# A change to a kernel

A Trainium2 kernel in raw Bass. Each change is traced through the code before it is run; then its result is given, and at the end why.

## The inputs

From the reference program:

~~~python
D_MODEL = 1024
BATCH = 1
SEQ = 256
DEPTH = 2
CTX_LEN = 256
GRID_W = 64
MLA_HEADS = 8
MLA_NOPE = 64
MLA_ROPE = 32
MLA_V = 64
MLA_QK = MLA_NOPE + MLA_ROPE
Q_LORA = 768
KV_LORA = 256
NA_HEADS = 8
NA_DIM = 64
NA_KH = 8
NA_KW = 16
D_FF = 4 * D_MODEL
N_BRANCH = 2
ROPE_BASE = 10000.0
ROPE_PAIRS = MLA_ROPE // 4
EPS = 1e-6
Q_BLOCK = 128
OFF_CQ = N_BRANCH * D_MODEL
OFF_CKV = OFF_CQ + Q_LORA
OFF_KR = OFF_CKV + KV_LORA
OFF_NA = OFF_KR + MLA_ROPE
IN_COLS = OFF_NA + 3 * NA_HEADS * NA_DIM
N_MEM = 256
GROUP_WIDTH = 512
D_MIX = 4 * GROUP_WIDTH
NORM_EPS = 1e-6
RET_HEADS = 4
RET_HEAD_DIM = 128
RET_CHUNK = 128
SSD_HEADS = 8
SSD_HEAD_DIM = 64
SSD_GROUPS = 2
SSD_STATE = 128
SSD_CONV = 4
SSD_CHUNK = 128
SSD_BC = SSD_GROUPS * SSD_STATE
SSD_CONV_DIM = GROUP_WIDTH + 2 * SSD_BC
SSD_NORM_GROUP = GROUP_WIDTH // SSD_GROUPS
DT_MIN = 1e-3
DT_MAX = 1e-1
A_INIT_MIN = 1.0
A_INIT_MAX = 16.0
SB_HEADS = 4
SB_HEAD_DIM = 128
SB_BLOCK = 128
MEM_HEADS = 4
MEM_HEAD_DIM = 128
def setup_inputs(seed=0):
    out = dict(first_inputs(seed))
    for name, value in second_inputs(seed + 1).items():
        if name != "x":
            out[name + "_2"] = value
    return out
def setup_inputs(seed=0):
    import zlib
    import numpy as np
    out = dict(_drawn_inputs(seed))
    spreads = {}
    factors = {'g_qa': 8.0,
     'g_mla_q': 8.0,
     'g_mla_k': 8.0,
     'g_na_q': 8.0,
     'g_na_k': 8.0,
     'rpb': 8.0,
     'pre_norm_g_2': 2.781,
     'post_norm_g_2': 4.782,
     'conv_b_2': 4.294,
     'd_skip_2': 200.0,
     'ssd_norm_g_2': 18.338,
     'mem_norm_g_2': 8.0}
    for name, (base, spread) in spreads.items():
        noise = np.random.default_rng([zlib.crc32(name.encode()), seed]).standard_normal(out[name].shape)
        drawn = base * np.exp(spread * noise) if base else spread * noise
        out[name] = jnp.asarray(drawn.astype(out[name].dtype))
    for name, factor in factors.items():
        out[name] = (out[name] * factor).astype(out[name].dtype)
    return out
~~~

## The kernel

This version passes the check below. Parts that the changes do not touch are left out, as marked.

~~~python
from contextlib import ExitStack
import numpy as np
import concourse.bass as bass
from concourse import mybir
F32 = mybir.dt.float32
ALU = mybir.AluOpType
ACT = mybir.ActivationFunctionType
AXX = mybir.AxisListType.X
P = 128
D, L, T, TC = 1024, 2, 256, 256
KT = D // P
TT = T + TC
QL, KVL, NH, NOPE, ROPE, VD = 768, 256, 8, 64, 32, 64
# ... lines 14 to 16 left out
EPS = 1e-6
# ... lines 18 to 20 left out
GRID, KW, KH = 64, 16, 8
NEG = -1e30
AHEAD = 3
VALUES_AT = (1, 4, 5)
QUAD = (0, 2, 1, 3)
LINE = 128
HALF = 8
TURN_BANKS, VALUE_BANKS, GATE_BANKS = (0, 1, 2, 3, 4), (5,), (6, 7)
LATE_BANKS = (0, 1, 2, 3, 4, 5)
QUERY_BANKS, LATENT_BANKS, QUERY_TILES = (1, 4), (2,), (None, (0,), (3,), (5,), (6,), (7,))
FILL_FROM, FILL_STEPS = (34, 18), (4, 2)
GATES = [4, 5, 6, 7, 0, 1, 2, 3] + list(range(8, 16))
ADA = 24
FIRST = 8
# ... lines 35 to 38 left out
GROUP = 3
# ... lines 40 to 44 left out
SMALL, SMALL_RAW, SMALL_HI = 1024, 6, 4
# ... lines 46 to 53 left out
def weight_entries():
    out = []
    late = [2 * FIRST]
    def add(key, src, l, k0, nk, cols):
        out.append((key, src, l, k0, nk, cols))
        if l == 0 and src != "w_ada":
            for _ in range(AFTER.get((key[0], *key[2:]), 0)):
                j = late[0]
                late[0] += 1
                add(("row", 0, j), "w_ada", 0, 0, KT, range(P * j, P * j + P))
    def halves(key, src, l, nk, cols):
        for a in range(2):
            add((*key, a), src, l, P * (nk // 2) * a, nk // 2, cols)
# ... lines 67 to 118 left out
    for l in range(L):
# ... lines 120 to 123 left out
        for n, i in enumerate(GATES):
            c0 = (O_RG, O_Z, O_SG, O_MG)[i // 4] + P * (i % 4)
            add(("gate", l, i), "w_in_2", l, 0, KT, range(c0, c0 + P))
            if n == 7:
                memory("memk", l, 3)
            if n == 13 and l == 0:
# ... lines 130 to 137 stand in the diff
            for i in range(3):
                memory("memk", l + 1, i)
            memory("memv", l + 1, 0)
    return out
def kind(key):
    return 1 if key[0] in SPLIT else 2 if key[0] in PLAIN2 else 3 if key[0] in SPLIT2 else None
def head_tile(gname, u):
    return (2 * (u // 4) + u % 2, u // 2 % 2) if gname[0] == "n" else divmod(u, 2)
def weight_chunks():
    chunks, place = [], {}
    for e in weight_entries():
        size = e[4] * len(e[5])
        if (not chunks or chunks[-1][1] + size > (SMALL if kind(e[0]) > 1 else SLOT)
# ... lines 151 to 156 left out
def ring_slots(chunks):
    out, small, held, big, pairs = [], {}, [], {}, {}
    for i, (entries, _) in enumerate(chunks):
# ... lines 160 to 165 left out
        elif new:
            small = {a: (-1, None if not i else big[a // 2][0]) for a in range(SMALL_RAW)}
            held = [pairs[0][0] if i else None] * SMALL_HI
            hi = -1
# ... lines 170 to 178 left out
        if kd == 3:
            hi = (hi + 1) % SMALL_HI
# ... lines 181 to 185 left out
def columns(sizes):
    at, out = 0, {}
# ... lines 188 to 191 left out
PARAMS, NPARAMS = columns([
# ... lines 193 to 199 left out
def program(nc, dram, numbers):
    chunks, place = weight_chunks()
    ctx = ExitStack()
    with ctx:
# ... lines 204 to 211 left out
        def signal(name, *key, by=1):
            s = sem(name)
            count[name] += by
            assert (name, *key) not in seen, (name, *key)
            seen[(name, *key)] = count[name]
            return s, by
        def event(name, *key):
            assert not numbers or (name, *key) in numbers, (name, *key)
            return sem(name), numbers.get((name, *key), 1)
        def buffers(ring_name, items):
            rings[ring_name], freed[ring_name] = items, [None] * len(items)
        def take(eng, ring_name, key, until, among=None):
            places = among or range(len(rings[ring_name]))
            s = places[turn.get((ring_name, among), 0) % len(places)]
            turn[ring_name, among] = turn.get((ring_name, among), 0) + 1
            if freed[ring_name][s] is not None:
                eng.wait_ge(*event(*freed[ring_name][s]))
            freed[ring_name][s] = until
            seen[("slot", ring_name, key)] = s
            return rings[ring_name][s]
# ... lines 232 to 235 left out
        def bank(key):
            return given("bank", key)
        buffers("bank", [ctx.enter_context(nc.psum_tensor(f"bank{i}", [P, 512], F32)) for i in range(BANKS)])
# ... lines 239 to 243 left out
        wide = sb("wide", [P, 16384 + 2 * HALF])
# ... lines 245 to 247 left out
        sq_all = sb("sq", [P, 4, TT])
# ... lines 249 to 255 left out
        par = sb("par", [P, NPARAMS])
# ... lines 257 to 272 left out
        probT = sb("probT", [P, 2, 4, T])
        stat = sb("stat", [P, 4, 4])
# ... lines 275 to 296 left out
        y2_hi = part("y2_hi", [P, 16, T], yT_at + 4 * HALF)
        probT_pair = [probT, nc.alloc_sbuf_tensor_at("probT1", [P, 2, 4, T], F32, offset=rs_at)]
        y2_lo = [part("y2_lo0", [P, KT, TT], x_at), part("y2_lo1", [P, KT, T], wide_at + 4 * (2048 + 2 * HALF))]
# ... lines 300 to 329 left out
        ident, ones, pair, eps, one = c("ident"), c("ones"), c("pair"), c("eps"), c("one")
        cq = lowrank[:, 0:3072].rearrange("p (k t) -> p k t", k=6)
        ckv = lowrank[:, 3072:4096].rearrange("p (k t) -> p k t", k=2)
        bias = lowrank[:, :].rearrange("p (q h k) -> p q h k", q=2, h=NH)
# ... lines 334 to 342 left out
        ada = wide[:, 0:16384].rearrange("p (j k c) -> p j k c", j=FIRST, k=KT)
        c_diag = lowrank[:, 0:2 * D]
        c_flat = c_rows[:, :, :].rearrange("p s k -> p (s k)")
        mv = wide[:, 12288:14336].rearrange("p (t e) -> p t e", t=4)
        nv = wide[:, 14336:16384].rearrange("p (t e) -> p t e", t=4)
        heads1 = {"mq": mq, "mk": mk, "nq": nq, "nk": nk, "cq": cq, "ckv": ckv}
        x2 = x[:, :, TC:TT]
        h2 = h[:, :, 0:T]
        mem = c_rows[:, :, :].rearrange("p s (k t) -> p (s k) t", t=T)
        memn = {"memn": x[:, :, 0:T], "memn_h": h[:, :, T:TT]}
        at = 2048 + 2 * HALF
        conv_in = wide[:, at:at + 8 * T].rearrange("p (i t) -> p i t", i=8)
        at += 8 * T
# ... lines 356 to 361 stand in the diff
        for name in ("rv", "sv", "memv", "xs"):
            vals2[name] = wide[:, at:at + 1024].rearrange("p (t e) -> p t e", t=2)
            at += 1024
        assert at <= 16384 + 2 * HALF
        gate = yT_all[:, HALF:HALF + KT * TT].rearrange("p (k t) -> p k t", t=T)
        yo = probT[:, :, :, :].rearrange("p a k t -> p (a k) t")
        du = prob_all[:, :, :].rearrange("p a t -> p (a t)")[:, 0:2 * W2].rearrange("p (a w) -> p a w", a=2)
        cbm = prob_all[:, :, :].rearrange("p a t -> p (a t)")[:, 2 * W2:4 * W2].rearrange("p (a w) -> p a w", a=2)
        rope_tmp = probT[:, 0, 0:2, :]
        work_all = probT[:, :, :, :].rearrange("p a k t -> p (a k t)")[:, 512:512 + 4 * W2]
        raw_all = probT[:, :, :, :].rearrange("p a k t -> p (a k t)")
        buffers("raw", [raw_all[:, TT * i:TT * i + TT] for i in range(4)])
        buffers("work", [work_all[:, W2 * i:W2 * i + W2] for i in range(4)])
        buffers("sb_abs", [cbm[:, i, :] for i in range(2)])
# ... lines 376 to 381 stand in the diff
            return y2_lo[0][:, k, 0:T] if k < 8 else y2_lo[1][:, k - 8, :]
        def c2(name):
            return con2[:, CONST2[name][0]:CONST2[name][1]]
# ... lines 385 to 423 left out
        def _(pe):
            used = {"chunk": -1, "open": set()}
            def next_bank(*key, until, among=None):
                return take(pe, "bank", key, until, among)
# ... lines 428 to 435 left out
            def split_weights(key):
                i, off, nk, w = place[key]
                piece = (i, half_of(key)) if slots[i][0] == 1 else (i,)
                if piece != used["chunk"]:
                    used["chunk"] = piece
                    pe.wait_ge(*event("w_lo", *piece))
                used["open"].add(piece)
                if slots[i][0] == 3:
                    both = small_hi[:, slots[i][3], :], small_lo[:, slots[i][1], :]
                else:
                    both = [w_parts[slots[i][3]][:, a, :] for a in range(2)]
                return [v[:, off:off + nk * w].rearrange("p (k w) -> p k w", k=nk) for v in both]
# ... lines 448 to 459 left out
            def full(ins, *key, more=False):
                ins.then_inc(*signal("psum_full", *key))
                for piece in used["open"]:
                    seen[("chunk_used", *piece)] = ("psum_full", *key)
                if not more:
                    used["open"] = set()
            def half_full(ins, *key):
                i = place[key][0]
                ins.then_inc(*signal("half_used", *key))
                seen[("chunk_used", i)] = ("half_used", *key)
                used["open"].discard((i,))
# ... lines 471 to 494 left out
            def half_tile(done, n, a, hi, lo, *key):
                ps = next_bank(*key, n, a, until=(done, *key[1:], n, a))
                full(split_linear(ps[:, 0:T], (*key, n), hi[:, :, cut[a]], lo[:, :, cut[a]], None), *key, n, a,
                     more=(a, n) != (1, KT - 1))
# ... lines 499 to 516 left out
            def nv_tile(l, i, t):
                ps = next_bank("nv", l, i, t, until=("v_copied", "nv", l, i, t))
                for a in range(2):
                    w = split_weights(("nv", l, i, a))
                    for k in range(4):
                        hi, lo = (v[:, 4 * a + k, P * t:P * t + P] for v in (h_hi1, h_lo1))
# ... lines 523 to 526 left out
            def split_values(name, l, lw, i):
                banks = [next_bank(name, l, i, t, until=("v_copied", name, l, i, t)) for t in range(2)]
                for a in range(2):
                    w = split_weights((name, lw, i, a))
                    for t in range(2):
                        for k in range(4):
                            hi, lo = (v[:, 4 * a + k, P * t:P * t + P] for v in (h2_hi, h2_lo))
# ... lines 534 to 598 left out
            def turn_modulation(l, j):
                ps = next_bank("adaT", l, j, until=("mod", l, j))
                row = given("tmp", ("ada", l, j))
# ... lines 602 to 628 left out
            for l in range(L):
# ... lines 630 to 634 left out
                banks = [next_bank("cq", l, i, until=(copied_by("cq", l), "cq", l, i)) for i in range(GROUP)]
# ... lines 636 to 706 left out
                for i in range(6):
                    g, part_of = divmod(i, 3)
                    by = ("q_added", l, 2 * g + 1) if part_of == 0 else ("roped", "mq", l, 4 * g + 2 * part_of - 1)
# ... lines 710 to 756 left out
                def gate_step(i):
# ... lines 758 to 763 left out
                    at = KT // FILL_STEPS[l]
# ... lines 765 to 775 left out
                banks = [next_bank("out", l, n, until=("x_attn", l, n)) for n in range(2)]
# ... lines 777 to 790 left out
                for g in range(NG):
                    if g == 0:
                        banks = [next_bank("ff1", l, n, until=("relu", l, n)) for n in range(2)]
# ... lines 794 to 837 left out
            for lw in range(L):
# ... lines 839 to 847 left out
                banks = [next_bank(name, l, i, until=(freed_by[name], name, l, i)) for name, i in PROJ2[0:2]]
# ... lines 849 to 924 left out
                def sb_tail(v):
                    pe.wait_ge(*event("sb_softplus", l, v))
                    ps = next_bank("sbT", l, v, until=("sb_tail", l, v), among=LATE_BANKS)
                    s = given("sq", ("sb", l, v))
# ... lines 929 to 931 left out
                def sb_value(hd):
# ... lines 933 to 935 left out
                    ps = next_bank("sbY", l, hd, until=("gated", l, 8 + hd), among=LATE_BANKS)
                    mm = causal_product(ps, vals2["sv"][:, :, P * hd:P * hd + P], given("work", ("sb_logit", l, hd)))
                    full(mm, "sbY", l, hd)
                def ret_mean(hd):
# ... lines 940 to 945 stand in the diff
                    ret_mean(hd)
                gate_tile(12)
                sb_tail(0)
                sb_tail(1)
# ... lines 950 to 955 stand in the diff
                if lw == 0:
                    memory_values(l, 0, 0, LATE_BANKS)
                sb_tail(2)
# ... lines 959 to 965 stand in the diff
                    hd, qt = divmod(u, 2)
                    pe.wait_ge(*event("copied2", "mq", l, hd))
                    pe.wait_ge(*event("copied2", "memk", l, hd))
                    return pe.matmul(ps[:, 0:T], heads2["mq"][:, hd, P * qt:P * qt + P], heads2["memk"][:, hd, :],
                                     start=True, stop=True)
                def mem_value(ps, hd):
                    for k in range(2):
                        pe.wait_ge(*event("v_copied", "memv", l, hd // 2, k))
                        mm = pe.matmul(ps[:, 0:T], vals2["memv"][:, k, P * hd:P * hd + P], probT[:, hd % 2, k, :],
                                       start=k == 0, stop=k == 1)
                    return mm
                def mem_gate(u):
                    if u in (1, 3):
                        gate_tile(14 + u // 2)
                    if u in (4, 7):
                        memory_values(l, 1, u // 7, LATE_BANKS)
                def output_half(ps, n, a):
                    w = split_weights(("out2", lw, n, a))
                    for k in range(8):
                        if n == 0:
                            pe.wait_ge(*event("y2_lo", l, 8 * a + k))
                        hi, lo = y2_hi[:, 8 * a + k, :], y2_rest(8 * a + k)
                        pe.matmul(ps[:, 0:T], w[0][:, k, :], hi, start=8 * a + k == 0, stop=False)
                        pe.matmul(ps[:, 0:T], w[0][:, k, :], lo, start=False, stop=False)
                        mm = pe.matmul(ps[:, 0:T], w[1][:, k, :], hi, start=False, stop=8 * a + k == 15)
                    if a == 0:
# ... lines 992 to 1000 stand in the diff
                        output_half(ps, n, 0)
                    output_half(ps, n, 1)
# ... lines 1003 to 1012 left out
        def _(sp):
            sp.dma_start(par[:, :], dram["par"]).then_inc(*signal("par_in", by=16))
            sp.dma_start(con[:, :], dram["con"]).then_inc(*signal("con_in", by=16))
            def first_chunk(j, after=None):
                if after is not None:
                    sp.wait_ge(*event(f"{'ada' if after in COLUMN_CHUNKS else 'rows'}_in{after}", after))
                name = f"ada_in{j}" if j in COLUMN_CHUNKS else f"rows_in{j}"
                sp.dma_start(ada[:, j, :, :], dram["ada"][j]).then_inc(*signal(name, j, by=16))
            def first_x(a, after):
                sp.wait_ge(*event(f"{'ada' if after in COLUMN_CHUNKS else 'rows'}_in{after}", after))
                half = slice(KT // 2 * a, KT // 2 * a + KT // 2)
                sp.dma_start(x[:, half, :], dram["x"][:, half, :]).then_inc(*signal(f"x_in{a}", by=16))
            at = [0]
            def weight_chunk(i):
                size = chunks[i][1]
                kd, slot, old, _, _ = slots[i]
                for j in old:
                    if slots[j][0] == 1:
                        sp.wait_ge(*event("w_lo", j, 1))
                    else:
                        sp.wait_ge(*event(*chunk_used(j)))
                to = small if kd > 1 else ring
                sp.dma_start(to[:, slot, 0:size], dram["w"][at[0]:at[0] + P * size].rearrange("(p s) -> p s", p=P)).then_inc(*signal(loaded(i), i, by=16))
                at[0] += P * size
# ... lines 1037 to 1044 left out
            for i in range(GROUP):
                weight_chunk(i)
            first_chunk(1, 3)
# ... lines 1048 to 1056 stand in the diff
                pool.wait_ge(*event("psum_full", "mv", l, 0, 3))
                pool.dma_start(bias[:, :, :, :], dram["bias"][l]).then_inc(*signal("bias_in", l, by=16))
                for b in range(ROWS, 48 if l == 0 else 0):
# ... lines 1060 to 1063 left out
                    pool.dma_start(prob_all[:, 2 * (b % 2):2 * (b % 2) + 2, :].rearrange("p a t -> p (a t)"),
                                   dram["rows0"][b - ROWS]).then_inc(*signal(f"rows0_in{b % 2}", b, by=16))
                for j in range(ADA if l == 0 else 0):
# ... lines 1067 to 1069 left out
                        pool.wait_ge(*event("row_used", 1, 2 * j - 3))
                    pool.dma_start(rows1[:, j % 2, :], dram["rows"][j]).then_inc(*signal(f"rows1_in{j % 2}", j, by=16))
            pool.wait_ge(*event("row_used", 1, 47))
# ... lines 1073 to 1078 stand in the diff
                r = take(act, "rs", (name, l), used)[0:rows, 0:w]
                act.wait_ge(*event("psum_full", "ss", name, l))
                act.activation(r, bank(("ss", name, l))[0:rows, 0:w], ACT.Ln, bias=eps[0:rows, :], scale=1.0 / n).then_inc(*signal("rs_log", name, l))
                act.wait_ge(*event("rs_log", name, l))
                act.activation(r, r, ACT.Exp, scale=-0.5).then_inc(*signal("rs", name, l))
            def square(name, l, k, n, src, rows=slice(0, P), kr=False):
# ... lines 1085 to 1087 left out
                s = take(act, "sq", (name, l, k), until)
# ... lines 1089 to 1091 left out
                act.activation(s[rows, 0:src.shape[-1]], src, ACT.Square).then_inc(*signal("squared", name, l, k))
            def half_square(name, l, k, a, done):
                s = take(act, "sq", (name, l, k), ("psum_full", "ss", name, l, 1)) if a == 0 else given("sq", (name, l, k))
                act.wait_ge(*event(*done, k, a))
                act.activation(s[:, cut[a]], x[:, k, cut[a]], ACT.Square).then_inc(*signal("squared", name, l, k, a))
            def half_rms(name, l, a, used):
                r = (take(act, "rs", (name, l), used) if a == 0 else given("rs", (name, l)))[:, cut[a]]
                act.wait_ge(*event("psum_full", "ss", name, l, a))
                act.activation(r, bank(("ss", name, l, a))[:, 0:T], ACT.Ln, bias=eps, scale=1.0 / D).then_inc(*signal("rs_log", name, l, a))
                act.wait_ge(*event("rs_log", name, l, a))
                act.activation(r, r, ACT.Exp, scale=-0.5).then_inc(*signal("rs", name, l, a))
# ... lines 1103 to 1112 left out
            def copy_values(name, l, i, t, dst, src_key):
                act.wait_ge(*event("psum_full", *src_key))
                act.activation(dst, bank(src_key)[:, 0:dst.shape[-1]], ACT.Copy).then_inc(*signal("v_copied", name, l, i, t))
            def modulation(l, j):
                row = take(act, "tmp", ("ada", l, j), ("psum_full", "adaT", l, j))
                act.wait_ge(*event("psum_full", "ada", l, j))
                act.activation(row[0:2, 0:256], bank(("ada", l, j))[0:2, 0:256], ACT.Copy).then_inc(*signal("ada_copied", l, j))
            def first_square(k):
                until = ("square_summed", "n1", 0, k) if k < 4 else ("square_used", "n1", 0, max(k, 5) - 1) if k < 6 else ("psum_full", "ss", "n1", 0)
                s = take(act, "sq", ("n1", 0, k), until)
                act.activation(s, x[:, k, :], ACT.Square).then_inc(*signal("squared", "n1", 0, k))
            def softmax(tiles, per, between=None, spare=None):
                for i in range(len(tiles) + AHEAD):
                    if i >= AHEAD:
# ... lines 1127 to 1135 left out
                        act.activation(probT_pair[(i - AHEAD) // 4 % 2 if per == 4 else 0][:, hd % 2, 0:w // P, P * qt:P * qt + P],
                                           bank((g, "T", v))[:, 0:w].rearrange("p (k q) -> p k q", q=P), ACT.Copy).then_inc(*signal("probT", g, v))
                    if i < len(tiles):
# ... lines 1139 to 1141 left out
                        act.activation(e[:, 0:w], bank((g, "S", u))[:, 0:w], ACT.Exp, bias=stat[:, u % 4, 0:1],
                                           accum_out=stat[:, u % 4, 1:2]).then_inc(*signal("exp", g, u))
# ... lines 1144 to 1163 left out
            def split_weights(key, ahead=2, later=0):
                pieces, end = splits_until(split_next["at"], key, ahead, later)
                for i, a in pieces:
                    if slots[i][0] == 1:
                        split_half(i, a)
                        continue
                    _, slot, _, pair, before = slots[i]
                    size = chunks[i][1]
                    act.wait_ge(*event(loaded(i), i))
                    for j in before:
                        for used in [chunk_used(j)] if slots[j][0] == 3 else [chunk_used(j, 0), chunk_used(j, 1)]:
                            act.wait_ge(*event(*used))
                    act.activation(small_hi[:, pair, 0:size], small[:, slot, 0:size], ACT.Copy).then_inc(*signal("w_hi", i))
                split_next["at"] = max(split_next["at"], end)
# ... lines 1178 to 1181 left out
            for l in range(L):
# ... lines 1183 to 1185 left out
                def high_n2(k, a):
# ... lines 1187 to 1189 left out
                    act.activation(h_hi2[l][:, k, cut[a]], given("raw", ("n2", l, k, a))[:, cut[a]], ACT.Identity,
                                   bias=mod(l, a)[:, 24 + k:25 + k]).then_inc(*signal("h_hi", "n2", l, k, a))
                def norm2():
                    rms("n2", l, D, P, cw, ("scaled", "n2", l, KT - 1))
                    for k in range(KT):
# ... lines 1195 to 1198 left out
                        for s in ((1, 0) if t0 == 0 else (0,)):
                            cols = slice((1 - s) * TC, (1 - s) * TC + TC)
                            ins = act.activation(h_hi2[l][:, k, cols], r[:, cols], ACT.Identity,
                                                 bias=mod(l, s)[:, 24 + k:25 + k])
# ... lines 1203 to 1225 left out
                def high_h(j):
                    k, _, both = streams(l)[j]
                    if l and j < KT:
                        act.wait_ge(*event("scaled", "n1", l, j))
                        act.activation(h_hi1[:, k, cut[0]], given("raw", ("n1", l, k))[:, cut[0]], ACT.Identity,
                                       bias=mod(l, 0)[:, k:k + 1]).then_inc(*signal("h_hi", "n1", l, j))
# ... lines 1232 to 1334 left out
                def split_gate(g, u):
# ... lines 1336 to 1341 left out
                    n, at = divmod(tile_index(l, g, u) - FILL_FROM[l], FILL_STEPS[l])
# ... lines 1343 to 1423 left out
            for lw in range(L):
# ... lines 1425 to 1431 left out
                for name, *i in PROJ2:
# ... lines 1433 to 1448 left out
                    elif name in ("sq", "sk", "mq"):
                        act.wait_ge(*event("psum_full", name, l, i))
                        act.activation(heads2[name][:, i, :], bank((name, l, i))[:, 0:T], ACT.Copy,
                                           scale=float(P) ** -0.5 if name == "mq" else 1.0).then_inc(*signal("copied2", name, l, i))
# ... lines 1453 to 1465 left out
                def gate_exp(n):
# ... lines 1467 to 1469 left out
                    act.activation(e[:, 0:T], bank(("gate", l, i))[:, 0:T], ACT.Exp, scale=-1.0).then_inc(*signal("gate_exp2", l, i))
# ... lines 1471 to 1476 left out
                for hd in range(8):
# ... lines 1478 to 1480 left out
                    act.activation(e[:, 0:W2], bank(("seg", l, hd))[:, 0:W2], ACT.Exp).then_inc(*signal("seg_exp", l, hd))
# ... lines 1482 to 1497 left out
                def sb_softplus(hd):
# ... lines 1499 to 1501 left out
                    act.activation(s2[:, 0:W2], s2[:, 0:W2], ACT.Exp).then_inc(*signal("sb_exp", l, hd))
                    act.wait_ge(*event("sb_exp", l, hd))
                    act.activation(s[:, 0:W2], s2[:, 0:W2], ACT.Ln, bias=one).then_inc(*signal("sb_log", l, hd))
                def sb_weight(hd):
                    z = given("work", ("sb_logit", l, hd))[:, 0:W2]
                    act.wait_ge(*event("sb_tail", l, hd))
                    act.activation(z, z, ACT.Exp).then_inc(*signal("sb_w", l, hd))
# ... lines 1509 to 1523 left out
                sb_softplus(2)
                sb_weight(1)
# ... lines 1526 to 1531 stand in the diff
                    memory_values(l, 0, 0)
                sb_weight(2)
                gate_logistic(13)
# ... lines 1535 to 1540 stand in the diff
                def with_memory(g, u):
                    if u in (2, 3):
                        split_weights(("out2", lw, 0, u % 2), 1)
# ... lines 1544 to 1546 left out
                        (gate_exp, gate_logistic)[u % 2](13 + u // 2)
                    if u in (4, 7):
                        memory_values(l, 1, u // 7)
# ... lines 1550 to 1555 stand in the diff
                    square("n4", l, k, KT, yo[:, k, :])
                if lw + 1 < L:
                    memory_keys(l + 1, 0)
                rms("n4", l, D, P, T, ("x_out", l, KT - 1))
# ... lines 1560 to 1566 left out
        def _(dve):
# ... lines 1568 to 1572 left out
            def copy(name, l, i, dst, rows=slice(0, P)):
                dve.wait_ge(*event("psum_full", name, l, i))
                dve.tensor_copy(dst, bank((name, l, i))[rows, 0:dst.shape[-1]]).then_inc(*signal("copied", name, l, i))
# ... lines 1576 to 1583 left out
            def scale_norm(name, l, k, dst, gain, rows, w, slot, last=True):
                dve.wait_ge(*event("rs", *slot))
                dve.scalar_tensor_tensor(dst, dst, gain, given("rs", slot)[rows, 0:w], ALU.mult, ALU.mult).then_inc(*signal("normed", name, l, k))
# ... lines 1587 to 1589 left out
            def softmax(tiles, per, y_out, between=None, beyond=None):
                for i in range(len(tiles) + AHEAD + 3):
                    if i < len(tiles):
# ... lines 1593 to 1600 left out
                        dve.tensor_reduce(stat[:, u % 4, 0:1], s[:, 0:w], AXX, ALU.max, negate=True).then_inc(*signal("neg_max", g, u))
                    if 1 <= i <= len(tiles):
# ... lines 1603 to 1606 left out
                        dve.tensor_scalar(e, e, stat[:, v % 4, 2:3], None, ALU.mult).then_inc(*signal("probs", g, v))
# ... lines 1608 to 1626 left out
            def split_weights(key, ahead=2, later=0):
                pieces, end = splits_until(split_next["at"], key, ahead, later)
                for i, a in pieces:
                    if slots[i][0] == 1:
                        split_half(i, a)
                        continue
                    _, slot, _, pair, _ = slots[i]
                    size = chunks[i][1]
                    dve.wait_ge(*event("w_hi", i))
                    dve.tensor_tensor(small_lo[:, slot, 0:size], small[:, slot, 0:size],
                                      small_hi[:, pair, 0:size].bitcast(F32), ALU.subtract).then_inc(*signal("w_lo", i))
                split_next["at"] = max(split_next["at"], end)
# ... lines 1639 to 1664 left out
            def row_products(l, b, w):
# ... lines 1666 to 1668 left out
                for s in range(2):
                    ins = dve.scalar_tensor_tensor((product1 if l else product if b < 40 else product2)[:, s, :], w, 1.0, c_rows[:, s, :], ALU.mult, ALU.mult,
                                                   accum_out=mod_sum[:, l, s, b:b + 1])
                ins.then_inc(*signal("row_used", l, b))
            def row_modulation(b, n):
                cols = slice(b, b + n)
                dve.wait_ge(*event("row_used", 0, b + n - 1))
                for s in (1, 0):
                    ins = dve.tensor_tensor(mod(0, s)[:, cols], mod_sum[:, 0, s, cols], p("b_ada", 0)[:, cols], ALU.add)
# ... lines 1678 to 1700 left out
            def modulation(l, j):
                a = bank(("adaT", l, j))[:, 0:4].rearrange("p (n s) -> p n s", s=2)
                dve.wait_ge(*event("psum_full", "adaT", l, j))
                for s in (1, 0):
                    ins = dve.tensor_tensor(mod(l, s)[:, 2 * j:2 * j + 2], a[:, :, s], p("b_ada", l)[:, 2 * j:2 * j + 2],
# ... lines 1706 to 1708 left out
                dve.tensor_scalar(memn[where][:, k, :], mem[:, k, :], p("mem", l - L)[:, k:k + 1], None,
                                  ALU.mult).then_inc(*signal(where, l, k))
            for l in range(L):
                t0 = q0(l)
                cw = TT - t0
                def scale_h(j):
# ... lines 1715 to 1720 left out
                    for s in both:
                        cols = slice((1 - s) * TC, (1 - s) * TC + TC)
                        ins = dve.scalar_tensor_tensor(h[:, k, cols], x[:, k, cols], amp[:, 0, k, s:s + 1],
                                                       given("rs", ("n1", l))[:, cols], ALU.mult, ALU.mult)
                    ins.then_inc(*signal("scaled", "n1", l, j))
                def low_h(j):
# ... lines 1727 to 1735 left out
                    for s in both:
                        cols = slice((1 - s) * TC, (1 - s) * TC + TC)
                        ins = dve.scalar_tensor_tensor(h_lo1[:, k, cols], h[:, k, cols], mod(l, s)[:, k:k + 1],
# ... lines 1739 to 1788 left out
                def gains(which, g, l):
                    for s in range(2):
                        at = 8 + 24 * which
# ... lines 1792 to 1919 left out
                    dve.tensor_tensor(v, v, given("sq", ("rope", i, l))[:, 0:cw], ALU.add).then_inc(*signal("q_added", l, i))
                def scale_query(h):
                    i, g = h // 2, h // 4
                    r = slice(NOPE * (h % 2), NOPE * (h % 2) + NOPE)
                    at = ROPE * QUAD.index(h % 4)
# ... lines 1925 to 1983 left out
                for k in range(KT):
                    dve.wait_ge(*event("b_hi", "y", l, k))
                    ins = dve.tensor_tensor(b_parts[:, 1, k, t0:TT], y_heads(k)[:, t0:TT],
# ... lines 1987 to 2017 left out
                def residual(n, base, done, *key):
                    dve.wait_ge(*event("psum_full", *key))
                    for s in ((1, 0) if t0 == 0 else (0,)):
                        cols = slice((1 - s) * TC, (1 - s) * TC + TC)
                        ins = dve.scalar_tensor_tensor(
# ... lines 2023 to 2055 left out
                for k in range(KT + 1 if l else 0):
                    if k < KT:
                        r = take(dve, "raw", ("n2", l, k), ("h_lo", "n2", l, k))
                        for s in ((1, 0) if t0 == 0 else (0,)):
                            cols = slice((1 - s) * TC, (1 - s) * TC + TC)
                            ins = dve.scalar_tensor_tensor(
# ... lines 2062 to 2064 left out
                    if k:
# ... lines 2066 to 2068 left out
                        for s in ((1, 0) if t0 == 0 else (0,)):
                            cols = slice((1 - s) * TC, (1 - s) * TC + TC)
                            ins = dve.scalar_tensor_tensor(h_parts[:, 1, v, cols], r[:, cols], mod(l, s)[:, 24 + v:25 + v],
# ... lines 2072 to 2125 left out
            for lw in range(L):
# ... lines 2127 to 2135 left out
                for name, *i in PROJ2:
                    i = i[0] if i else 0
                    split_weights((name, lw, i, 1) if name in ("rv", "sv") else ("dt", lw) if name == "dt" else (name, lw, i), 3)
                    if name == "xbc":
# ... lines 2140 to 2145 left out
                        for j in range(1, 4):
                            ins = dve.scalar_tensor_tensor(xbc[:, i, j:T], conv_in[:, i, 0:T - j], taps[:, 3 - j:4 - j],
# ... lines 2148 to 2203 left out
                    dve.tensor_tensor(y2_rest(k), y2(k), y2_hi[:, k, :].bitcast(F32), ALU.subtract).then_inc(*signal("y2_lo", l, k))
# ... lines 2205 to 2248 left out
                    dve.tensor_scalar(z, bank(("sbS", l, hd))[:, 0:W2], float(P) ** -0.5, None,
                                      ALU.mult).then_inc(*signal("sb_logit", l, hd))
# ... lines 2251 to 2314 left out
                def with_memory(g, u):
                    if u in (2, 3):
                        split_weights(("out2", lw, 0, u % 2), 1)
                    if u > 3:
                        low_y(4 + u)
                    if 2 <= u < 6:
                        (gate_silu, gate_product)[u % 2](13 + u // 2)
# ... lines 2322 to 2327 stand in the diff
                        dve.wait_ge(*event("psum_full", "memv", l, 1, 1))
                        for k in range(KT):
                            memory_gain(l + 1, k)
                    dve.wait_ge(*event("psum_full", "out2", l, n))
                    dve.tensor_copy(yo[:, n, :], bank(("out2", l, n))[:, 0:T]).then_inc(*signal("out_copied", l, n))
# ... lines 2333 to 2335 left out
                for k in range(KT):
                    then(dve.scalar_tensor_tensor(yo[:, k, :], yo[:, k, :], p("post", lw)[:, k:k + 1],
                                                  given("rs", ("n4", l))[:, 0:T], ALU.mult, ALU.mult))
                    dve.tensor_tensor(x2[:, k, :], x2[:, k, :], yo[:, k, :], ALU.add).then_inc(*signal("x_out", l, k))
# ... lines 2340 to 2342 left out
def lay_out(a):
# ... lines 2344 to 2350 left out
    def feature_major(v):
        return np.ascontiguousarray(v.T.reshape(KT, P, -1).transpose(1, 0, 2))
# ... lines 2353 to 2373 left out
    par = np.zeros((P, NPARAMS), np.float32)
# ... lines 2375 to 2383 left out
    rows = T // GRID
    q, k = np.arange(T)[:, None], np.arange(T)[None, :]
    qr, qc, kr, kc = q // GRID, q % GRID, k // GRID, k % GRID
    kh = min(KH, rows)
    r_start = np.clip(qr - kh // 2, 0, rows - kh)
# ... lines 2389 to 2392 left out
    bias = np.where(inside, a["rpb"][:, :, dr, dc], np.float32(NEG))
    bias = np.ascontiguousarray(bias.reshape(L, NH, 2, P, T).transpose(0, 3, 2, 1, 4)).astype(np.float32)
    rows = np.ascontiguousarray(np.stack([
        block(("row",), "w_ada", 1, 0, KT, range(256 * j, 256 * j + 256)) for j in range(ADA)]))
    ada = np.ascontiguousarray(np.stack([
        block(("column",) if j in COLUMN_CHUNKS else ("row",), "w_ada", 0, 0, KT, range(256 * j, 256 * j + 256)).reshape(P, KT, 256)
# ... lines 2399 to 2405 stand in the diff
    con = np.zeros((P, NCONST), np.float32)
    put = lambda arr, table, name, v, r=slice(0, P): arr.__setitem__((r, slice(*table[name])), v)
    put(con, CONST, "ident", np.eye(P))
# ... lines 2409 to 2421 left out
    row = (t // GRID).astype(np.float32)[None, :] * inv[:, None]
# ... lines 2423 to 2442 left out
def kernel(**inputs):
    import concourse.bacc as bacc
    from concourse.bass_utils import run_bass_kernel_spmd
    arrays = lay_out({k: np.asarray(v) for k, v in inputs.items()})
# ... lines 2447 to 2457 stand in the diff
~~~

## The check

Each version is built for the chip and then run in the instruction-level simulator with its race detector on. The run must end, and the outputs must be finite and agree with the reference within bounds. A version can fail by a data race, a semaphore race, a deadlock, NaN or inf, wrong values, a read of memory that it has not written, or a refusal by the build. The simulator fills memory that was never written with NaN and refuses most reads of bytes that still belong to an earlier tile.

## Change 1, to the kernel above

~~~diff
--- before.py
+++ after.py
@@ -130,8 +130,13 @@
                 memory("memv", l, 0)
             if n == 15:
                 memory("memv", l, 1)
-        for n in range(KT):
-            halves(("out2", l, n), "w_out_2", l, 16, range(P * n, P * n + P))
+        if l + 1 < L:
+            for n in range(KT):
+                halves(("out2", l, n), "w_out_2", l, 16, range(P * n, P * n + P))
+        else:
+            for c in range(2):
+                for a in range(8):
+                    add(("out2", l, c, a), "w_out_2", l, 2 * P * a, 2, range(512 * c, 512 * c + 512))
         if l + 1 < L:
             for t in PROJ2[0:2]:
                 projection(l + 1, *t)
@@ -356,6 +361,7 @@
         xbc = wide[:, at:at + 2048].rearrange("p (i t) -> p i t", i=8)
         at += 2048
         heads2, vals2 = {}, {}
+        turned_at = at
         for name in ("rq", "rk", "sq", "sk", "mq", "memk"):
             heads2[name] = wide[:, at:at + 1024].rearrange("p (h t) -> p h t", h=4)
             at += 1024
@@ -376,6 +382,9 @@
         con2 = lowrank[:, 0:NCONST2]
         dt_row = cq_last[:, 0:T]
         delta = lowrank[:, NCONST2:NCONST2 + 96].rearrange("p (a w) -> p a w", a=6)
+        x_turned = wide[:, turned_at:turned_at + 2 * D].rearrange("p (t f) -> p t f", t=2)
+        post_row = heads2["sq"].rearrange("p h t -> p (h t)")
+        final = probT[:, :, :, :].rearrange("p a k t -> p (a k t)").rearrange("p (t f) -> p t f", t=2)
         def y2(k):
             return x[:, k, 0:T] if k < 8 else conv_in[:, k - 8, :]
         def y2_rest(k):
@@ -940,6 +949,14 @@
                     pe.wait_ge(*event("ret_y", l, hd))
                     ps = next_bank("retM", l, hd, until=("ret_centre", l, hd), among=LATE_BANKS)
                     full(pe.matmul(ps[:, 0:T], ones, y2(hd), start=True, stop=True), "retM", l, hd)
+                def turn_x(j):
+                    c, t = divmod(j, 2)
+                    if lw + 1 < L:
+                        return
+                    ps = next_bank("x_turn", j, until=("x_turned", j), among=LATE_BANKS)
+                    for i in range(4):
+                        mm = pe.transpose(ps[:, P * i:P * i + P], x2[:, 4 * c + i, P * t:P * t + P], ident)
+                    full(mm, "x_turn", j)
                 sb_scores(0)
                 sb_scores(1)
                 for hd in range(4):
@@ -950,6 +967,7 @@
                 sb_scores(2)
                 for hd in range(4):
                     sum_squares(("ret", hd), l, 1, T, among=LATE_BANKS)
+                turn_x(0)
                 sb_scores(3)
                 gate_tile(13)
                 sb_value(0)
@@ -959,7 +977,10 @@
                 sb_value(1)
                 if lw == 0:
                     memory_values(l, 0, 1, LATE_BANKS)
+                turn_x(1)
+                turn_x(2)
                 sb_tail(3)
+                turn_x(3)
                 sb_value(2)
                 sb_value(3)
                 def mem_score(ps, u):
@@ -992,9 +1013,36 @@
                         half_full(mm, "out2", lw, n, 0)
                     else:
                         full(mm, "out2", l, n)
+                def output_rows(banks, c, a):
+                    w = split_weights(("out2", lw, c, a))
+                    for t in range(2):
+                        for i in range(2):
+                            k = 2 * a + i
+                            if c == 0 and t == 0:
+                                pe.wait_ge(*event("y2_lo", l, k))
+                            hi, lo = (v[:, P * t:P * t + P] for v in (y2_hi[:, k, :], y2_rest(k)))
+                            pe.matmul(banks[t][:, :], hi, w[0][:, i, :], start=k == 0, stop=False)
+                            pe.matmul(banks[t][:, :], hi, w[1][:, i, :], start=False, stop=False)
+                            mm = pe.matmul(banks[t][:, :], lo, w[0][:, i, :], start=False, stop=k == 15)
+                        if a == 7:
+                            full(mm, "out2", l, c, t, more=t == 0)
+                    if a < 7:
+                        half_full(mm, "out2", lw, c, a)
+                def row_banks(c):
+                    return [next_bank("out2", l, c, t, until=("row_scaled", c, t), among=QUERY_BANKS if c else GATE_BANKS)
+                            for t in range(2)]
                 def first_half():
-                    output_half(next_bank("out2", l, 0, until=("out_copied", l, 0), among=GATE_BANKS), 0, 0)
+                    if lw + 1 < L:
+                        output_half(next_bank("out2", l, 0, until=("out_copied", l, 0), among=GATE_BANKS), 0, 0)
+                    else:
+                        output_rows(row_banks(0), 0, 0)
                 softmax_attention([(("memory", l), u, 2, mem_score, mem_value) for u in range(8)], 2, mem_gate, first_half)
+                if lw + 1 == L:
+                    for j in range(1, 16):
+                        if j in (1, 8):
+                            banks = row_banks(1) if j == 8 else [bank(("out2", l, 0, t)) for t in range(2)]
+                        output_rows(banks, j // 8, j % 8)
+                    break
                 for n in range(KT):
                     ps = bank(("out2", l, 0)) if n == 0 else next_bank("out2", l, n, until=("out_copied", l, n))
                     if n:
@@ -1048,9 +1096,12 @@
             first_chunk(2, 0)
             for i in range(GROUP, len(chunks)):
                 weight_chunk(i)
-            sp.wait_ge(*event("x_out", 2 * L - 1, KT - 1))
-            sp.dma_start(dram["out"], x2).then_inc(*signal("result_stored", by=16))
-            sp.wait_ge(*event("result_stored"))
+            for t in range(2):
+                for a in range(2):
+                    sp.wait_ge(*event("row_out", a, t))
+                    sp.dma_start(dram["out"][t][:, 512 * a:512 * a + 512],
+                                 final[:, t, 512 * a:512 * a + 512]).then_inc(*signal("result_stored", t, a, by=16))
+            sp.wait_ge(*event("result_stored", 1, 1))
         @block.gpsimd
         def _(pool):
             for l in range(L):
@@ -1073,6 +1124,8 @@
             pool.dma_start(mem, dram["mem"]).then_inc(*signal("mem_in", by=16))
             pool.wait_ge(*event("psum_full", "out", L - 1, KT - 1))
             pool.dma_start(con2, dram["con2"]).then_inc(*signal("con2_in", by=16))
+            pool.wait_ge(*event("psum_full", "sbS", 2 * L - 1, 3))
+            pool.dma_start(post_row, dram["post"]).then_inc(*signal("post_in", by=16))
         @block.scalar
         def _(act):
             def rms(name, l, n, rows, w, used):
@@ -1526,6 +1579,13 @@
                 gate_split(13)
                 gate_exp(13)
                 sb_softplus(3)
+                def turn_x(j):
+                    c, t = divmod(j, 2)
+                    if lw + 1 == L:
+                        act.wait_ge(*event("psum_full", "x_turn", j))
+                        act.activation(x_turned[:, t, 512 * c:512 * c + 512], bank(("x_turn", j))[:, :],
+                                       ACT.Copy).then_inc(*signal("x_turned", j))
+                turn_x(0)
                 high_y(0)
                 high_y(1)
                 if lw == 0:
@@ -1535,6 +1595,8 @@
                 sb_weight(3)
                 if lw == 0:
                     memory_values(l, 0, 1)
+                for j in range(1, 4):
+                    turn_x(j)
                 high_y(2)
                 high_y(3)
                 gate_split(14)
@@ -1550,6 +1612,26 @@
                 softmax([(("memory", l), u, T) for u in range(8)], 2, with_memory)
                 for k in range(12, 16):
                     high_y(k)
+                def row_square(c, t):
+                    s = take(act, "sq", ("row", c, t), ("row_squared", c, t))
+                    act.wait_ge(*event("psum_full", "out2", l, c, t))
+                    act.activation(s, bank(("out2", l, c, t))[:, :], ACT.Square,
+                                   accum_out=stat[:, 2 * c + t, 3:4]).then_inc(*signal("row_squared", c, t))
+                if lw + 1 == L:
+                    for j in range(16):
+                        split_weights(("out2", lw, j // 8, j % 8), 3)
+                        if j == 9:
+                            row_square(0, 0)
+                            row_square(0, 1)
+                    for t in range(2):
+                        row_square(1, t)
+                        act.wait_ge(*event("row_squared", 1, t))
+                        act.wait_ge(*event("row_mean", t))
+                        act.activation(delta[:, 1, t:t + 1], stat[:, 2 + t, 3:4], ACT.Ln, bias=delta[:, 0, t:t + 1],
+                                       scale=1.0 / D).then_inc(*signal("row_log", t))
+                        act.wait_ge(*event("row_log", t))
+                        act.activation(delta[:, 2, t:t + 1], delta[:, 1, t:t + 1], ACT.Exp, scale=-0.5).then_inc(*signal("row_rs", t))
+                    break
                 for k in range(KT):
                     split_weights(("out2", lw, k, 1), 3)
                     act.wait_ge(*event("out_copied", l, k))
@@ -2322,6 +2404,29 @@
                 softmax([(("memory", l), u, T) for u in range(8)], 2, y_out, with_memory)
                 for k in range(12, 16):
                     low_y(k)
+                def row_scale(c, t):
+                    dve.wait_ge(*event("row_squared", c, t))
+                    dve.tensor_tensor(final[:, t, 512 * c:512 * c + 512], bank(("out2", l, c, t))[:, :],
+                                      post_row[:, 512 * c:512 * c + 512], ALU.mult).then_inc(*signal("row_scaled", c, t))
+                if lw + 1 == L:
+                    for j in range(16):
+                        split_weights(("out2", lw, j // 8, j % 8), 3)
+                        if j == 9:
+                            dve.wait_ge(*event("post_in"))
+                            row_scale(0, 0)
+                            row_scale(0, 1)
+                            for t in range(2):
+                                dve.tensor_scalar(delta[:, 0, t:t + 1], stat[:, t, 3:4], 1.0 / D, EPS,
+                                                  ALU.mult, ALU.add).then_inc(*signal("row_mean", t))
+                    for t in range(2):
+                        row_scale(1, t)
+                        dve.wait_ge(*event("row_rs", t))
+                        for a in range(2):
+                            row = final[:, t, 512 * a:512 * a + 512]
+                            dve.wait_ge(*event("row_scaled", a, t))
+                            dve.scalar_tensor_tensor(row, row, delta[:, 2, t:t + 1], x_turned[:, t, 512 * a:512 * a + 512],
+                                                     ALU.mult, ALU.add).then_inc(*signal("row_out", a, t))
+                    break
                 for n in range(KT):
                     split_weights(("out2", lw, n, 1), 3)
                     if lw + 1 < L and n == 0:
@@ -2399,7 +2504,8 @@
         for j in range(FIRST)]))
     rows0 = np.ascontiguousarray(np.stack([
         block(("row",), "w_ada", 0, 0, KT, range(P * b, P * b + P)) for b in range(ROWS, 48)]))
-    return {"w": w, "par": par, "rows": rows, "rows0": rows0, "ada": ada, "bias": bias, "mem": feature_major(a["mem_2"][0]),
+    post = np.ascontiguousarray(np.broadcast_to(a["post_norm_g_2"][L - 1][None, :], (P, D)))
+    return {"w": w, "post": post, "par": par, "rows": rows, "rows0": rows0, "ada": ada, "bias": bias, "mem": feature_major(a["mem_2"][0]),
             "x": feature_major(np.concatenate([a["ctx"][0], a["x"][0]])), **fixed}
 def constants():
     i = np.arange(P)
@@ -2447,11 +2553,11 @@
     def build(numbers):
         nc = bacc.Bacc("TRN2", target_bir_lowering=False, num_devices=1, dynamic_dma_scratch_size=1024)
         dram = {n: nc.dram_tensor(f"in_{n}", v.shape, F32, kind="ExternalInput").ap() for n, v in arrays.items()}
-        dram["out"] = nc.dram_tensor("out_0", (P, KT, T), F32, kind="ExternalOutput").ap()
+        dram["out"] = nc.dram_tensor("out_0", (T // P, P, D), F32, kind="ExternalOutput").ap()
         return nc, program(nc, dram, numbers)
     _, numbers = build({})
     nc, again = build(numbers)
     assert again == numbers
     r = run_bass_kernel_spmd(nc, [{f"in_{n}": v for n, v in arrays.items()}], core_ids=[0])
     out = r.results[0]["out_0"]
-    return np.ascontiguousarray(out.transpose(2, 1, 0).reshape(1, T, D))
+    return np.ascontiguousarray(out.reshape(1, T, D))
~~~

### Trace

1. The hunks in order.
 - `weight_entries`: in the last layer `out2` becomes 16 entries (c 0..1, a 0..7) of 2 row blocks × 512 columns.
 - Views: `x_turned` over `rq`,`rk`; `post_row` over `sq`; `final` over `probT`.
 - PE: `turn_x(0..3)` in LATE_BANKS; `output_rows` and `row_banks` in GATE_BANKS and QUERY_BANKS; a loop of 15 more chunks.
 - SP: four stores on `result_stored`. Pool: a DMA into `post_row`, `post_in`.
 - ACT: `turn_x`, `row_square`, the Ln/Exp pair. DVE: `row_scale`, `row_mean`, the final sum.
 - Host: `post` array, output shape (2,128,1024), reshape.

2. Weights. An old entry holds 8·128 = 1024 values per partition, a new one 2·512 = 1024, equal to SMALL. There are 16 either way, so the `w` total and the slot rotation keep their size. Entry a covers rows 256a..256a+255; for a=7 that is 1792..2047, the end of D_MIX = 2048. In `output_rows`, k = 2a+i runs 0..15, matching those rows. Softmax's early `split_weights(("out2", lw, 0, u % 2), 1)` finds keys (0,0) and (0,1), which exist and come first in order.

3. Matmul shapes. `hi` and `lo` are [128,128], `w` slices [128,512], output `banks[t][:, :]` 512 fp32, one 2 KiB bank. The three products hi·w0, hi·w1, lo·w0 are the old three with operands swapped, so token rows come out. `start` is true only on the first product at k=0 in each bank; `stop` on the last at k=15. The two open groups sit in different banks. The Trainium skill's PSUM page says a first-matmul clear covers just the bank written, so neither group erases the other.

4. Chunk release. For a<7 `half_full(mm, "out2", lw, c, a)` sits on the last matmul of t=1. For a=7, t=0 signals with `more=True` and t=1 closes the open set, so the recorded release is the later one. Keys ("out2",1,c,a) do not collide with layer 0's ("out2",0,n,0). Do ACT and DVE stall on this with lookahead 3 and four hi slots? At j=9 they have split to chunk 11, needing chunk 7 used. PE chunk 8 needs only banks 1 and 4, released by the memory softmax, and not `row_scaled`. No cycle arises there.

5. `turn_x` writes. `x_turned` is turned_at..+2048, exactly the first two heads, `rq` and `rk`. j=0..3 fill (c,t) = (0,0),(0,1),(1,0),(1,1), each 512 columns. Are `rq`,`rk` still being read? The retention products come before `ret_mean`, which PE issues before `turn_x(0)`; the TensorE page says matmuls complete in program order, and ACT waits for `psum_full x_turn`. The source `x2` is columns TC..TT of `x`, while `y2` and `y2_rest` for k<8 use columns 0..T, so the residual is intact. Token block t and feature block 4c+i are transposed into columns 128i, as needed.

6. LATE_BANKS rotation in lw=1, counting the calls from scores 0 as slot 0 and assuming one bank each for the scores and sums: S0,S1 → 0,1; retM → 2..5; T0,T1 → 0,1; S2 → 2; four sums → 3,4,5,0; x0 → 1; S3 → 2; Y0 → 3; T2 → 4; Y1 → 5; x1 → 0; x2 → 1; T3 → 2; x3 → 3; Y2 → 4; Y3 → 5. x2 waits for `x_turned(0)`, which ACT does after `sb_softplus(3)`. That needs S3, issued before x2. x3 waits for `gated(8)`, after Y0, issued earlier; DVE's place for it is left out. The ACT side of `turn_x(1..3)` follows `sb_weight(3)`, which needs only `sb_tail(3)`, issued before `turn_x(3)`. The values 2 and 3 need weights ACT finishes before. No printed wait points backwards.

7. `row_banks(0)` takes both gate banks where one was taken before. Could the second wait for gate 15 in a cycle? `mem_gate` issues gates 14 and 15 at u=1 and 3, and ACT/DVE process 15 at u=4 and 5. Where `softmax_attention` calls `first_half` is left out. If it runs after the scores and turns for those tiles, the wait is met. The printed lines show no cycle, but this is a real open point.

8. `post_row`. Pool waits for `psum_full sbS 3` of l=3, the last score product that reads `sq`, then writes 1024 columns. DVE waits `post_in` before its first `row_scale`; the later ones follow on the same engine. The array is [128,1024], matching.

9. `final` over `probT`. Columns 0..511 and 1024..1535 are what the memory softmax uses for even and odd heads. `row_scale(0,t)` waits `row_squared(0,t)`, which follows the out2 sums on PE after all memory values. Columns 512..1023 and 1536..2047 belong to `work`; `row_scale(1,t)` comes after all of `y2` was consumed, thus after every reader. The waits close this.

10. Statistics. `row_square` takes `sq` slots of [128,512], the bank's shape, and accumulates into `stat[:, 2c+t, 3:4]`, indices 0..3 in range; column 3 is not among the columns 0..2 shown in softmax. DVE waits for the square before reading the bank, so ACT and DVE do not collide. `row_mean` = ss0/D + EPS; Ln(ss1/D + mean) and Exp(−0.5·) give 1/rms over all 1024 features. `delta` rows 0,1,2 are separate, and ACT waits `row_squared(1,t)`, `row_mean(t)`, `row_log(t)` before each dependent read. `row_mean` needs j=9 on DVE, which depends on ACT's earlier squares only.

11. Final sum: y·post·rs + x. DVE waits `row_scaled(a,t)` and `row_rs(t)`; the latter is later on ACT's FIFO than every `x_turned` write. `row_scaled` rises (0,0),(0,1),(1,0),(1,1) to 4, each awaited after issue. For t=0, a=0 needs 1 and a=1 needs 3, both already issued.

12. Stores. `row_out` is signalled in the order t then a, 1..4, and SP waits in that order. `result_stored` is shared by four DMAs, but only the total 64 is awaited. The DMA page warns that intermediate values prove nothing; no intermediate value is used. The host reshape of (2,128,1024) to (1,256,1024) matches row 128t+p.

13. The riskiest new access is the second gate bank in `row_banks(0)`, with its unseen call point, and `gated(8)` behind x3. The riskiest visible write, `final` over `probT`, is closed by `row_squared`. No certain fault emerges; a pass is forecast, with a deadlock as the main alternative.

Verdict before the run: it passes the check (chance of passing: 77 in 100).

### Result

The version passed the check. It also gave the right result on a Trainium2 chip.

## Why change 1 passed

A near version failed with a data race:

~~~text
PsumBankConflict: PSUM bank conflict (core 0): DVE READ(bank7) and the earlier Activation READ(bank7) both use PSUM bank 7, partitions 0-31, and nothing orders them: the earlier instruction is Activation instruction #1567 and engine DVE is only synchronized with Activation instructions through #1566.
Prior Instruction I-17692 : ACT Activation wait:S[psum_full]>=849 out=[dt.float32@sq_set:[[2048, 128], [1, 512]], dt.float32@stat_set+3:[[16, 128], [1, 1]]] in=[dt.float32@bank7_set:[[512, 128], [1, 512]], 0, 1, 0] func=ActivationFunctionType.Square  update:S[row_squared]++1
[cut]
~~~

From that version to this one:

~~~diff
--- before.py
+++ after.py
@@ -2406,5 +2406,5 @@
                     low_y(k)
                 def row_scale(c, t):
-                    dve.wait_ge(*event("psum_full", "out2", l, c, t))
+                    dve.wait_ge(*event("row_squared", c, t))
                     dve.tensor_tensor(final[:, t, 512 * c:512 * c + 512], bank(("out2", l, c, t))[:, :],
                                       post_row[:, 512 * c:512 * c + 512], ALU.mult).then_inc(*signal("row_scaled", c, t))
@@ -2417,5 +2417,4 @@
                             row_scale(0, 1)
                             for t in range(2):
-                                dve.wait_ge(*event("row_squared", 0, t))
                                 dve.tensor_scalar(delta[:, 0, t:t + 1], stat[:, t, 3:4], 1.0 / D, EPS,
                                                   ALU.mult, ALU.add).then_inc(*signal("row_mean", t))
~~~

The easiest place to break is the pair of readers of each last-layer output bank. ACT's `row_square` reads `bank(("out2", l, c, t))` for the Square, and DVE's `row_scale` reads the same bank for the product with `post_row`. Both need only the finished sums, so a wait on `psum_full` would let them read together.

The line that keeps them apart is `dve.wait_ge(*event("row_squared", c, t))` in `row_scale`: the Square's own increment is what DVE waits for.

The near version had `psum_full` there. Its message names ACT instruction #1567, a Square on bank 7 with `update:S[row_squared]++1`, and a DVE read of bank 7, with DVE synchronized only through #1566. The DVE instruction itself is cut; it is likely the `tensor_tensor` of `row_scale`, and bank 7 lies in `GATE_BANKS`, so c=0.

The near version's `row_squared` wait stood before `row_mean`, after both `row_scale` calls, too late for the banks. Now the wait inside `row_scale` also covers `stat[:, t, 3:4]`, so its removal there is safe.

The rule is in the message and in the Trainium skill's PSUM page: ScalarE and VectorE must not use one bank and quadrant at once, reads included. The near version on a chip is not run.

The trace in hindsight. The forecast was right. Step 10 decided it: "DVE waits for the square before reading the bank", though step 13 ranked other places as riskier.

Step 4, "needs only banks 1 and 4": `output_rows` also waits for `w_lo` through `split_weights`.

Step 9, "Columns 512..1023 and 1536..2047 belong to `work`": `work_all` is one run from 512, so reaching 2047 takes in 1024..1535 too. The waits still close it, as chunk 7 of c=0 follows all sixteen `y2_lo`.

Step 10, "depends on ACT's earlier squares only": DVE also waits for `post_in` and the weight splits first.

Steps 4, 6 and 7 leaned on left-out lines: softmax's bank releases, the place of `gated(8)` and the call of `first_half`. The pass settles those deadlock doubts for this version.

To carry over. When a change lets ScalarE and VectorE both read a finished PSUM bank, check that one waits for the other's completion, since a shared wait on the matmul orders neither against the other.
